# A change to a kernel

A Trainium2 kernel in raw Bass for eight cores. Each change is traced through the code before it is run; then its result is given, and at the end why.

## The inputs

From the reference program:

~~~python
D_MODEL = 2048
BATCH = 8
SEQ = 2048
DEPTH = 1
HEAD_DIM = 128
N_HEADS_SB = 8
N_HEADS_FOX = 8
D_SB = N_HEADS_SB * HEAD_DIM
D_FOX = N_HEADS_FOX * HEAD_DIM
D_FF = -(-8 * D_MODEL // (3 * 256)) * 256
Q_BLOCK = 128
RMS_EPS = 1e-6
SPLIT_SIZES = (D_SB, D_SB, D_SB, D_FOX, D_FOX, D_FOX, N_HEADS_FOX, D_MODEL, D_MODEL)
SPLIT_POINTS = (D_SB, 2 * D_SB, 3 * D_SB,
                3 * D_SB + D_FOX, 3 * D_SB + 2 * D_FOX, 3 * D_SB + 3 * D_FOX,
                3 * D_SB + 3 * D_FOX + N_HEADS_FOX,
                3 * D_SB + 3 * D_FOX + N_HEADS_FOX + D_MODEL)
D_IN = 3 * D_SB + 3 * D_FOX + N_HEADS_FOX + 2 * D_MODEL
kernel_name = "hybrid_stickbreak_forgetting_gated_block"
def setup_inputs(seed: int = 0) -> dict:
    key = jax.random.key(seed)
    ks = jax.random.split(key, 14)
    f32 = jnp.float32
    def dense(k, fan_in, fan_out):
        return jax.random.normal(k, (DEPTH, fan_in, fan_out), f32) * (fan_in ** -0.5)
    def gain(k):
        return 1.0 + 0.02 * jax.random.normal(k, (DEPTH, D_MODEL), f32)
    return {
        "x": jax.random.normal(ks[0], (BATCH, SEQ, D_MODEL), f32),
        "norm_mix_pre": gain(ks[1]),
        "norm_mix_post": gain(ks[2]),
        "w_in": dense(ks[3], D_MODEL, D_IN),
        "b_forget": 3.0 + 0.1 * jax.random.normal(ks[4], (DEPTH, N_HEADS_FOX), f32),
        "w_branch_sb": dense(ks[5], D_SB, D_MODEL),
        "w_branch_fox": dense(ks[6], D_FOX, D_MODEL),
        "w_out": dense(ks[7], D_MODEL, D_MODEL),
        "norm_ffn_pre": gain(ks[8]),
        "norm_ffn_post": gain(ks[9]),
        "w_ffn_gate": dense(ks[10], D_MODEL, D_FF),
        "w_ffn_up": dense(ks[11], D_MODEL, D_FF),
        "w_ffn_down": dense(ks[12], D_FF, D_MODEL),
    }
~~~

## The kernel

This version passes the check below. Parts that the changes do not touch are left out, as marked.

~~~python
import numpy as np
import ml_dtypes
from contextlib import ExitStack
import concourse.bass as bass
import concourse.mybir as mybir
from concourse.bass_utils import run_bass_kernel_spmd
F32 = mybir.dt.float32
BF16 = mybir.dt.bfloat16
AF = mybir.ActivationFunctionType
ALU = mybir.AluOpType
D = 2048
S = 2048
NH = 8
DH = 128
DFF = 5632
DIN = 10248
KC = D // 128
FC = DFF // 128
NB = S // 128
NCH = S // 512
EPS = 1e-6
SCALE = DH ** -0.5
COL_F = 6144
COL_GSB = 6152
COL_GFX = 8200
EPOCH = 30000
class Res:
    __slots__ = ("name", "w", "rs")
    def __init__(self, name):
        self.name = name
        self.w = None
        self.rs = {}
class DSem:
    __slots__ = ("sem", "count")
    def __init__(self, sem):
        self.sem = sem
        self.count = 0
class Eng:
    def __init__(self, kb, name):
        self.kb = kb
        self.name = name
        self.sem = kb.new_sem("e_" + name)
        self.own_sems = {self.sem}
        self.count = 0
        self.waited = {}
        self.prog = []
    def wait(self, ev):
        sem, val = ev
        if self.waited.get(sem, 0) >= val:
            return
        self.prog.append(("w", sem, val))
        self.waited[sem] = val
    def tick(self):
        if self.count >= EPOCH:
            self.sem = self.kb.new_sem("e_" + self.name)
            self.own_sems.add(self.sem)
            self.count = 0
        self.count += 1
        return (self.sem, self.count)
    def replay(self, eng):
        for it in self.prog:
            if it[0] == "w":
                eng.wait_ge(it[1], it[2])
            else:
                _, calls, sem, inc = it
                ins = None
                for meth, kw in calls:
                    ins = getattr(eng, meth)(**kw)
                    if inc == 16:
                        ins.then_inc(sem, 16)
                if inc == 1:
                    ins.then_inc(sem, 1)
class KB:
    def __init__(self, nc, stack):
# ... lines 75 to 82 left out
    def new_sem(self, name):
        self.nsem += 1
        return self.stack.enter_context(self.nc.semaphore(f"{name}_{self.nsem}"))
    def dsem(self, name):
        return DSem(self.new_sem("d_" + name))
    @staticmethod
    def _deps(reads, writes):
        evs = []
        for r in reads:
            if r.w is not None:
                evs.append(r.w)
        for r in writes:
            if r.w is not None:
                evs.append(r.w)
            for s, v in r.rs.items():
                evs.append((s, v))
        return evs
    @staticmethod
    def _commit(ev, reads, writes):
        s, v = ev
        for r in reads:
            if r.rs.get(s, 0) < v:
                r.rs[s] = v
        for r in writes:
            r.w = ev
            r.rs = {}
    def op(self, E, meth, kw, reads=(), writes=()):
        return self.group(E, [(meth, kw)], reads, writes)
    def group(self, E, calls, reads=(), writes=()):
        for ev in self._deps(reads, writes):
            if E is self.pe and ev[0] in E.own_sems:
                continue
            E.wait(ev)
        ev = E.tick()
        E.prog.append(("o", list(calls), ev[0], 1))
        self._commit(ev, reads, writes)
        return ev
    def dma(self, Q, ds, out, in_, reads=(), writes=()):
        return self.dma_multi(Q, ds, [(out, in_)], reads, writes)
    def dma_multi(self, Q, ds, pairs, reads=(), writes=()):
        for ev in self._deps(reads, writes):
            Q.wait(ev)
        Q.prog.append(("o", [("dma_start", dict(out=o, in_=i)) for o, i in pairs], ds.sem, 16))
        ds.count += 16 * len(pairs)
        ev = (ds.sem, ds.count)
        self._commit(ev, reads, writes)
        return ev
class Alloc:
    BASE = 16512
    LIMIT = 16512 + 212736
    def __init__(self, nc):
# ... lines 134 to 137 left out
        self.dead = []
    def mark(self):
        return self.top
    def release(self, m):
        keep = []
        for it in self.live:
            (self.dead if it[0] >= m else keep).append(it)
        self.live = keep
        self.top = m
    def kill(self, res):
        keep = []
        for it in self.live:
# ... lines 150 to 170 left out
class Filler:
    def __init__(self, items, nticks):
        self.items = list(items)
        self.left = max(1, nticks)
        self.credit = 0.0
    def tick(self):
        if self.items:
            self.credit += len(self.items) / max(1, self.left)
        self.left -= 1
        while self.credit >= 1.0 - 1e-9 and self.items:
            self.items.pop(0)()
            self.credit -= 1.0
    def burst(self, k):
        for _ in range(k):
            if self.items:
                self.items.pop(0)()
    def flush(self):
        while self.items:
            self.items.pop(0)()
class Slot:
    def __init__(self, kb, name, shape, dtype, dma=False):
        self.t = kb.al.alloc(name, shape, dtype)
        self.r = Res(name)
        kb.al.register(kb.al.last_off, kb.al.last_end, self.r)
        self.ds = kb.dsem(name) if dma else None
        self.kb = kb
        self.name = name
        self.off = kb.al.last_off
    def view(self, shape, dtype):
        kb = self.kb
        kb.al.n += 1
        return kb.nc.alloc_sbuf_tensor_at(f"{self.name}_v{kb.al.n}", shape, dtype, offset=self.off)
def build_nc(debug=None, upto=99):
    nc = bass.Bass("TRN2", target_bir_lowering=False)
    G = {}
    G["xT"] = nc.dram_tensor("xT", [D, S], F32, kind="ExternalInput").ap()
    G["wqkv_t"] = nc.dram_tensor("wqkv_t", [48, 128, KC, 128], F32, kind="ExternalInput").ap()
    G["wf_t"] = nc.dram_tensor("wf_t", [128, KC, 8], F32, kind="ExternalInput").ap()
    G["wg_t"] = nc.dram_tensor("wg_t", [32, 128, KC, 128], F32, kind="ExternalInput").ap()
    G["wb_t"] = nc.dram_tensor("wb_t", [KC, 128, 2 * NH, 128], F32, kind="ExternalInput").ap()
    G["wo_t"] = nc.dram_tensor("wo_t", [KC, 128, KC, 128], F32, kind="ExternalInput").ap()
    G["wfg_t"] = nc.dram_tensor("wfg_t", [FC, 128, KC, 128], F32, kind="ExternalInput").ap()
    G["wfu_t"] = nc.dram_tensor("wfu_t", [FC, 128, KC, 128], F32, kind="ExternalInput").ap()
    G["wfd_t"] = nc.dram_tensor("wfd_t", [KC, 128, FC, 128], F32, kind="ExternalInput").ap()
    G["gains_d"] = nc.dram_tensor("gains", [128, 4 * KC], F32, kind="ExternalInput").ap()
    G["bf_d"] = nc.dram_tensor("bfg", [128, 128], F32, kind="ExternalInput").ap()
    G["cbf_d"] = nc.dram_tensor("cbf", [128, 7 * 128], BF16, kind="ExternalInput").ap()
    G["cf_d"] = nc.dram_tensor("cf32", [128, 2 * 128], F32, kind="ExternalInput").ap()
    G["outT"] = nc.dram_tensor("outT", [D, S], F32, kind="ExternalOutput").ap()
    G["OTs"] = nc.dram_tensor("OTs", [2 * NH, DH, S], BF16).ap()
    G["mixs"] = nc.dram_tensor("mixs", [D, S], F32).ap()
    G["hs"] = nc.dram_tensor("hs", [D, S], F32).ap()
    G["ffs"] = nc.dram_tensor("ffs", [D, S], F32).ap()
    G["dbg"] = None
    if debug is not None:
        G["dbg"] = {k: nc.dram_tensor("dbg_" + k, shp, dt, kind="ExternalOutput").ap()
                    for k, (shp, dt) in debug.items()}
    with ExitStack() as top:
        arena = top.enter_context(nc.sbuf_tensor("arena", [128, 212736], mybir.dt.uint8))
        kb = KB(nc, top)
        kb.al = Alloc(nc)
        banks = []
        for i in range(8):
            t = top.enter_context(nc.psum_tensor(f"ps{i}", [128, 512], F32))
            banks.append((t, Res(f"ps{i}")))
        _emit(nc, kb, banks, G, upto)
        with nc.Block() as block:
            @block.sync
            def _(e):
                kb.sp.replay(e)
            @block.tensor
            def _(e):
                kb.pe.replay(e)
            @block.scalar
            def _(e):
                kb.act.replay(e)
            @block.vector
            def _(e):
                kb.dve.replay(e)
            @block.gpsimd
            def _(e):
                kb.pool.replay(e)
    return nc
def _emit(nc, kb, banks, G, upto):
    PE, ACT, DVE, POOL, SP = kb.pe, kb.act, kb.dve, kb.pool, kb.sp
    al = kb.al
    xT = G["xT"]
    wqkv_t, wf_t, wg_t, wb_t, wo_t = G["wqkv_t"], G["wf_t"], G["wg_t"], G["wb_t"], G["wo_t"]
    wfg_t, wfu_t, wfd_t = G["wfg_t"], G["wfu_t"], G["wfd_t"]
    gains_d, bf_d, cbf_d, cf_d, outT = G["gains_d"], G["bf_d"], G["cbf_d"], G["cf_d"], G["outT"]
    OTs, mixs, hs, ffs, dbg = G["OTs"], G["mixs"], G["hs"], G["ffs"], G["dbg"]
    final_events = []
    cbf = Slot(kb, "cbf", [128, 7 * 128], BF16, dma=True)
    cf = Slot(kb, "cf", [128, 2 * 128], F32, dma=True)
    gains = Slot(kb, "gains", [128, 4 * KC], F32, dma=True)
    bfg = Slot(kb, "bfg", [128, 128], F32, dma=True)
    kb.dma(SP, cbf.ds, cbf.t[:, :], cbf_d, writes=[cbf.r])
    kb.dma(SP, cf.ds, cf.t[:, :], cf_d, writes=[cf.r])
    kb.dma(SP, gains.ds, gains.t[:, :], gains_d, writes=[gains.r])
    kb.dma(SP, bfg.ds, bfg.t[:, :], bf_d, writes=[bfg.r])
    ones_bf = cbf.t[:, 0:128]
    negtri_bf = cbf.t[:, 128:256]
    negones_bf = cbf.t[:, 256:384]
    mstrict_bf = cbf.t[:, 384:512]
    mincl_bf = cbf.t[:, 512:640]
    zeros_bf = cbf.t[:, 640:768]
    ident_bf = cbf.t[:, 768:896]
    tri_f = cf.t[:, 0:128]
    ones_f = cf.t[:, 128:256]
    rstd2 = Slot(kb, "rstd2", [128, S], F32)
    rstdm = Slot(kb, "rstdm", [128, S], F32)
    m_u = al.mark()
    biasT = Slot(kb, "biasT", [128, NCH, NH, NB], F32)
    uT = Slot(kb, "uT", [128, KC, S], BF16)
    m_w = al.mark()
    wf32 = Slot(kb, "wf32", [128, KC, 8], F32, dma=True)
    wfb = Slot(kb, "wfb", [128, KC, 8], BF16)
    zf = Slot(kb, "zf", [128, 128], F32)
    tots = Slot(kb, "tots", [128, 128], F32)
    pre = Slot(kb, "pre", [128, 136], F32)
    cumL = Slot(kb, "cumL", [128, 128], F32)
    wst = [Slot(kb, f"wst{i}", [128, KC, 128], F32, dma=True) for i in range(3)]
    wbf = [[Slot(kb, f"wbf{s}_{j}", [128, KC, 128], BF16) for j in range(3)] for s in range(2)]
    def dump(name, src_ap, src_res, dst_ap=None):
        if dbg is None or name not in dbg:
            return
        ds = kb.dsem("dbg" + name)
        ev = kb.dma(SP, ds, dbg[name] if dst_ap is None else dst_ap, src_ap, reads=[src_res])
        final_events.append(ev)
    def finish():
        for ev in final_events:
            SP.wait(ev)
    def rstd_from_banks(bank_ids, dst_t, dst_r, col0, tmp):
        for i, bi in enumerate(bank_ids):
            bt, br = banks[bi]
            sl = slice(col0 + i * 512, col0 + (i + 1) * 512)
            kb.op(DVE, "tensor_scalar", dict(out=tmp.t[:, 0:512], in0=bt[:, :], scalar1=1.0 / D, scalar2=EPS,
                                             op0=ALU.mult, op1=ALU.add), writes=[br, tmp.r])
            kb.op(ACT, "activation", dict(out=tmp.t[:, 0:512], in_=tmp.t[:, 0:512], func=AF.Ln), writes=[tmp.r])
            kb.op(ACT, "activation", dict(out=dst_t[:, sl], in_=tmp.t[:, 0:512], func=AF.Exp, scale=-0.5),
                  reads=[tmp.r], writes=[dst_r])
    m0 = al.mark()
    xs = [Slot(kb, f"xs{i}", [128, S], F32, dma=True) for i in range(2)]
    sq = [Slot(kb, f"sq{i}", [128, S], BF16) for i in range(2)]
    rstd1 = Slot(kb, "rstd1", [128, S], F32)
    tmp = Slot(kb, "tmp1", [128, 512], F32)
    for c in range(KC):
        x = xs[c % 2]
        q = sq[c % 2]
        kb.dma(SP, x.ds, x.t[:, :], xT[c * 128:(c + 1) * 128, :], writes=[x.r])
        kb.op(ACT, "activation", dict(out=q.t[:, :], in_=x.t[:, :], func=AF.Square),
              reads=[x.r], writes=[q.r])
        for tc in range(NCH):
            bt, br = banks[tc]
            kb.op(PE, "matmul", dict(out=bt[:, :], lhsT=ones_bf, rhs=q.t[:, tc * 512:(tc + 1) * 512],
                                     start=(c == 0), stop=(c == KC - 1)),
                  reads=[q.r, cbf.r], writes=[br])
    rstd_from_banks([0, 1, 2, 3], rstd1.t, rstd1.r, 0, tmp)
    for c in range(KC):
        x = xs[c % 2]
        kb.dma(SP, x.ds, x.t[:, :], xT[c * 128:(c + 1) * 128, :], writes=[x.r])
        kb.op(DVE, "scalar_tensor_tensor", dict(out=uT.t[:, c, :], in0=x.t[:, :], scalar=gains.t[:, c:c + 1],
                                                in1=rstd1.t[:, :], op0=ALU.mult, op1=ALU.mult),
              reads=[x.r, gains.r, rstd1.r], writes=[uT.r])
    dump("rstd1", rstd1.t[:, :], rstd1.r)
    if dbg is not None and "uT" in dbg:
        dump("uT", uT.t[:, :, :], uT.r, dbg["uT"].rearrange("(c p) t -> p c t", p=128))
    al.release(m0)
    if upto <= 1:
        return finish()
    def stage2():
        m0 = al.mark()
        tots2, pre2, cumL2 = tots.t, pre.t, cumL.t
        kb.dma(SP, wf32.ds, wf32.t[:, :, :], wf_t, writes=[wf32.r])
        kb.op(DVE, "tensor_copy", dict(out=wfb.t[:, :, :], in_=wf32.t[:, :, :]), reads=[wf32.r], writes=[wfb.r])
        bF, rF = banks[4]
        for blk in range(NB):
            calls = [("matmul", dict(out=bF[:, blk * 8:(blk + 1) * 8], lhsT=uT.t[:, k, blk * 128:(blk + 1) * 128],
                                     rhs=wfb.t[:, k, :], start=(k == 0), stop=(k == KC - 1))) for k in range(KC)]
            kb.group(PE, calls, reads=[uT.r, wfb.r], writes=[rF])
        kb.op(DVE, "tensor_tensor", dict(out=zf.t[:, :], in0=bF[:, 0:128], in1=bfg.t[:, :], op=ALU.add),
              reads=[bfg.r], writes=[rF, zf.r])
        kb.op(ACT, "activation", dict(out=zf.t[:, :], in_=zf.t[:, :], func=AF.Exp, scale=-1.0), writes=[zf.r])
        kb.op(DVE, "tensor_scalar_add", dict(out=zf.t[:, :], in0=zf.t[:, :], scalar1=1.0), writes=[zf.r])
        kb.op(ACT, "activation", dict(out=zf.t[:, :], in_=zf.t[:, :], func=AF.Ln), writes=[zf.r])
        bW, rW = banks[5]
        bT, rT = banks[6]
        kb.op(PE, "matmul", dict(out=bW[:, 0:128], lhsT=tri_f, rhs=zf.t[:, :], start=True, stop=True),
              reads=[zf.r, cf.r], writes=[rW])
        kb.op(PE, "matmul", dict(out=bT[:, 0:128], lhsT=ones_f, rhs=zf.t[:, :], start=True, stop=True),
              reads=[zf.r, cf.r], writes=[rT])
        kb.op(DVE, "tensor_copy", dict(out=tots2[:, :], in_=bT[:, 0:128]), writes=[rT, tots.r])
        kb.op(DVE, "memset", dict(ap=pre2[:, 0:8], constant=0.0), writes=[pre.r])
        for blk in range(1, NB + 1):
            kb.op(DVE, "tensor_tensor", dict(out=pre2[:, blk * 8:(blk + 1) * 8], in0=pre2[:, (blk - 1) * 8:blk * 8],
                                             in1=tots2[:, (blk - 1) * 8:blk * 8], op=ALU.add),
                  reads=[tots.r], writes=[pre.r])
        kb.op(DVE, "tensor_tensor", dict(out=cumL2[:, :], in0=bW[:, 0:128], in1=pre2[:, 0:128], op=ALU.add),
              reads=[pre.r], writes=[rW, cumL.r])
        for c in range(NCH):
            for h in range(NH):
                pc = 4 * (c + 1) * 8 + h
                kb.op(DVE, "tensor_scalar", dict(out=biasT.t[:, c, h, :], in0=cumL.t[:, h:128:8],
                                                 scalar1=pre.t[:, pc:pc + 1], scalar2=None,
                                                 op0=ALU.subtract),
                      reads=[cumL.r, pre.r], writes=[biasT.r])
        dump("cumL", cumL2[:, :], cumL.r)
        if dbg is not None and "biasT" in dbg:
            dump("biasT", biasT.t[:, :, :, :].rearrange("p a b c -> p (a b c)"), biasT.r)
        al.release(m0)
    m0 = al.mark()
    qkv = []
    for par in range(2):
        q_ = Slot(kb, f"qT{par}", [128, S], BF16)
        k_ = Slot(kb, f"kT{par}", [128, S], BF16)
        v_ = Slot(kb, f"V{par}", [128, NB, 128], BF16)
        qkv.append((q_, k_, v_, None))
    VT = Slot(kb, "VT", [128, S], BF16)
    Eb = [Slot(kb, f"E{i}", [128, 512], F32) for i in range(2)]
    SPb = [Slot(kb, f"SP{i}", [128, 512], BF16) for i in range(4)]
    Wb = [Slot(kb, f"W{i}", [128, 512], BF16) for i in range(4)]
    Rb = [[Slot(kb, f"R{p}_{i}", [128, 512], BF16) for i in range(2)] for p in range(2)]
    rec = Slot(kb, "rec", [128, 512], F32)
    ocp = Slot(kb, "ocp", [128, 512], F32)
    Ost = [Slot(kb, f"Ost{i}", [128, 512], BF16, dma=True) for i in range(2)]
    OT_res = [[Res(f"OT{hh}_{c}") for c in range(NCH)] for hh in range(2 * NH)]
    cnt = {"w": 0, "p": 0, "z": 0, "o": 0}
    zb = [banks[2], banks[3], banks[4], banks[5]]
    pb = [banks[0], banks[1]]
    def load_head(hh, ws):
        br, h = divmod(hh, NH)
        casts = []
        for j in range(3):
            ci = br * 24 + j * 8 + h
            sl = wst[cnt["w"] % 3]
            cnt["w"] += 1
            kb.dma(SP, sl.ds, sl.t[:, :, :], wqkv_t[ci], writes=[sl.r])
            dst = wbf[ws][j]
            def cast(sl=sl, dst=dst):
                kb.op(DVE, "tensor_copy", dict(out=dst.t[:, :, :], in_=sl.t[:, :, :]), reads=[sl.r], writes=[dst.r])
            casts.append(cast)
        return casts
    def proj_items(ws, par):
        wq, wk, wv = wbf[ws]
        qT, kT, V, V2 = qkv[par]
        items = []
        def qk_item(wsl, dst, tc, sc):
            st_ = {}
            def f0():
                bt, br_ = pb[cnt["p"] % 2]
                cnt["p"] += 1
                st_["b"] = (bt, br_)
                kb.group(PE, [("matmul", dict(out=bt[:, :], lhsT=wsl.t[:, k, :],
                                              rhs=uT.t[:, k, tc * 512:(tc + 1) * 512],
                                              start=(k == 0), stop=False)) for k in range(KC // 2)],
                         reads=[wsl.r, uT.r], writes=[br_])
            def f1():
                bt, br_ = st_["b"]
                kb.group(PE, [("matmul", dict(out=bt[:, :], lhsT=wsl.t[:, k, :],
                                              rhs=uT.t[:, k, tc * 512:(tc + 1) * 512],
                                              start=False, stop=(k == KC - 1))) for k in range(KC // 2, KC)],
                         reads=[wsl.r, uT.r], writes=[br_])
                kb.op(DVE, "tensor_scalar", dict(out=dst.t[:, tc * 512:(tc + 1) * 512], in0=bt[:, :],
                                                 scalar1=sc, scalar2=None, op0=ALU.mult),
                      writes=[br_, dst.r])
            return [f0, f1]
        def vt_items():
            its = []
            for tc in range(NCH):
                its += qk_item(wv, VT, tc, 1.0)
            def tr(g):
                def f():
                    bt, br_ = pb[cnt["p"] % 2]
                    cnt["p"] += 1
                    btb = bt[:, :].bitcast(BF16)
                    kb.group(PE, [("transpose", dict(out=btb[:, j * 128:(j + 1) * 128],
                                                     in_=VT.t[:, (8 * g + j) * 128:(8 * g + j + 1) * 128],
                                                     identity=ident_bf)) for j in range(8)],
                             reads=[VT.r, cbf.r], writes=[br_])
                    kb.op(DVE, "tensor_copy", dict(out=V.t[:, 8 * g:8 * g + 8, :].rearrange("p a b -> p (a b)"),
                                                   in_=btb[:, 0:1024]), writes=[br_, V.r])
                return f
            its += [tr(0), tr(1)]
            return its
        for tc in range(NCH):
            items += qk_item(wk, kT, tc, 1.0)
        items += vt_items()
        for tc in range(NCH):
            items += qk_item(wq, qT, tc, SCALE)
        return items
    def store_O(hh, c, ost):
        kb.dma(SP, ost.ds, OTs[hh, :, c * 512:(c + 1) * 512], ost.t[:, :], reads=[ost.r],
               writes=[OT_res[hh][c]])
    def attn_sb(hh, par, filler):
        qT, kT, V, V2 = qkv[par]
        seq = []
        for c in range(NCH):
            blocks = list(range(4 * c + 3, -1, -1))
            for j, b in enumerate(blocks):
                seq.append((c, j, b, len(blocks)))
        N = len(seq)
        stt = {}
        ste = {}
        def A_pe(g):
            c, j, b, n = seq[g]
            o = max(0, 128 * (b - 4 * c))
            diag = b >= 4 * c
            zi = cnt["z"]
            cnt["z"] += 1
            bz, rz = zb[zi % 4]
            e, sp = Eb[zi % 2], SPb[zi % 4]
            stt[g] = (o, diag, bz, rz, sp, Wb[zi % 4])
            ste[g] = e
            if j == 0:
                bO, rO = banks[6 + c % 2]
                kb.op(PE, "matmul", dict(out=bO[:, :], lhsT=zeros_bf, rhs=uT.t[:, 0, 0:512], start=True, stop=True),
                      reads=[cbf.r, uT.r], writes=[rO])
                for R_ in Rb[c % 2]:
                    kb.op(POOL, "memset", dict(ap=R_.t[:, :], constant=0.0), writes=[R_.r])
            kb.op(PE, "matmul", dict(out=bz[:, o:512], lhsT=kT.t[:, b * 128:(b + 1) * 128],
                                     rhs=qT.t[:, c * 512 + o:(c + 1) * 512], start=True, stop=True),
                  reads=[kT.r, qT.r], writes=[rz])
# ... lines 493 to 504 left out
        def B1(g):
# ... lines 506 to 508 left out
            R = Rb[c % 2][j % 2]
# ... lines 510 to 553 left out
    def attn_fox(hh, par, filler):
# ... lines 555 to 560 left out
        N = len(seq)
        stt = {}
        zb2 = [banks[2], banks[3]]
        def A_pe(g):
            c, b, n = seq[g]
            o = max(0, 128 * (b - 4 * c))
            zi = cnt["z"]
            cnt["z"] += 1
            bz, rz = zb2[zi % 2]
            stt[g] = (o, bz, rz, Wb[zi % 4])
            if b == 0:
                (bO, rO), (bD, rD) = banks[4 + 2 * (c % 2)], banks[5 + 2 * (c % 2)]
                kb.group(PE, [("matmul", dict(out=bO[:, :], lhsT=zeros_bf, rhs=uT.t[:, 0, 0:512], start=True, stop=True)),
                              ("matmul", dict(out=bD[:, :], lhsT=zeros_bf, rhs=uT.t[:, 0, 0:512], start=True, stop=True))],
                         reads=[cbf.r, uT.r], writes=[rO, rD])
            kb.op(PE, "matmul", dict(out=bz[:, o:512], lhsT=kT.t[:, b * 128:(b + 1) * 128],
                                     rhs=qT.t[:, c * 512 + o:(c + 1) * 512], start=True, stop=True),
                  reads=[kT.r, qT.r], writes=[rz])
        def A_act(g):
            c, b, n = seq[g]
            o, bz, rz, p = stt[g]
            kb.op(ACT, "activation", dict(out=p.t[:, o:512], in_=bz[:, o:512], func=AF.Exp,
                                          bias=biasT.t[:, c, h, b:b + 1]),
                  reads=[biasT.r], writes=[rz, p.r])
            if b >= 4 * c:
                kb.op(POOL, "tensor_tensor", dict(out=p.t[:, o:o + 128], in0=p.t[:, o:o + 128],
                                                  in1=mincl_bf, op=ALU.mult),
                      reads=[cbf.r], writes=[p.r])
        def B(g):
            c, b, n = seq[g]
            o, bz, rz, p = stt.pop(g)
            (bO, rO), (bD, rD) = banks[4 + 2 * (c % 2)], banks[5 + 2 * (c % 2)]
            last = (b == n - 1)
            kb.group(PE, [("matmul", dict(out=bO[:, o:512], lhsT=V.t[:, b, :], rhs=p.t[:, o:512],
                                          start=False, stop=last, skip_group_check=True)),
                          ("matmul", dict(out=bD[:, o:512], lhsT=ones_bf, rhs=p.t[:, o:512],
                                          start=False, stop=last, skip_group_check=True))],
                     reads=[V.r, p.r, cbf.r], writes=[rO, rD])
            if last:
                ost = Ost[cnt["o"] % 2]
                cnt["o"] += 1
                kb.op(ACT, "activation", dict(out=rec.t[:, :], in_=bD[:, :], func=AF.Copy), writes=[rD, rec.r])
                kb.op(DVE, "tensor_copy", dict(out=ocp.t[:, :], in_=bO[:, :]), writes=[rO, ocp.r])
                kb.op(DVE, "reciprocal", dict(out=rec.t[:, :], in_=rec.t[:, :]), writes=[rec.r])
                kb.op(DVE, "tensor_tensor", dict(out=ost.t[:, :], in0=ocp.t[:, :], in1=rec.t[:, :], op=ALU.mult),
                      reads=[rec.r, ocp.r], writes=[ost.r])
                store_O(hh, c, ost)
        for g in range(min(2, N)):
            A_pe(g)
# ... lines 610 to 612 left out
            if g + 1 < N:
                A_act(g + 1)
            B(g)
            if g + 2 < N:
                A_pe(g + 2)
            filler.tick()
    heads = list(range(2 * NH)) if upto >= 4 else G.get("dbg_heads", [0, 8])
    for cst in load_head(heads[0], 0):
        cst()
    if len(heads) > 1:
        for cst in load_head(heads[1], 1):
            cst()
    for it in proj_items(0, 0):
        it()
    stage2()
    for i, hh in enumerate(heads):
        items = proj_items((i + 1) % 2, (i + 1) % 2) if i + 1 < len(heads) else []
        if i + 2 < len(heads):
            casts = load_head(heads[i + 2], i % 2)
            items[8:8] = casts
        filler = Filler(items, 40)
        if hh < NH:
            attn_sb(hh, i % 2, filler)
        else:
            attn_fox(hh, i % 2, filler)
        filler.flush()
    if dbg is not None and "OT" in dbg:
        ds = kb.dsem("dbgOT")
        allr = [OT_res[hh][c] for hh in heads for c in range(NCH)]
        for hh in heads:
            ev = kb.dma(SP, ds, dbg["OT"][hh], OTs[hh], reads=allr)
        final_events.append(ev)
    al.release(m_w)
    if upto <= 3:
        return finish()
    TH = 1024
    NQ = S // 512
    mix_res = [[Res(f"mix{c}_{q}") for q in range(NQ)] for c in range(KC)]
    h_res = [[Res(f"h{c}_{q}") for q in range(NQ)] for c in range(KC)]
    ff_res = [[Res(f"ff{c}_{q}") for q in range(NQ)] for c in range(KC)]
    nofill = Filler([], 1)
    def stat_mm(bi, sq_ap, sq_res, c):
        sb_t, sb_r = banks[bi]
        kb.op(PE, "matmul", dict(out=sb_t[:, :], lhsT=ones_bf, rhs=sq_ap, start=(c == 0), stop=(c == KC - 1)),
              reads=[sq_res, cbf.r], writes=[sb_r])
    def wview(w, c0, kc):
        return w[:, c0:c0 + 128].rearrange("(k p) c -> p k c", p=128)
    def hpass_items(hf, sbank0):
        xh = [Slot(kb, f"xh{i}", [128, 512], F32, dma=True) for i in range(2)]
# ... lines 662 to 665 left out
        items = []
        def mk(c, tc, n):
            def f():
                q = 2 * hf + tc
                tsl = slice(q * 512, (q + 1) * 512)
                xx, mm, hh_, qq = xh[n % 2], mh[n % 2], hst[n % 2], sqh[n % 3]
                kb.dma(SP, xx.ds, xx.t[:, :], xT[c * 128:(c + 1) * 128, tsl], writes=[xx.r])
                kb.dma(SP, mm.ds, mm.t[:, :], mixs[c * 128:(c + 1) * 128, tsl], reads=[mix_res[c][q]], writes=[mm.r])
                kb.op(DVE, "scalar_tensor_tensor", dict(out=hh_.t[:, :], in0=mm.t[:, :], scalar=gains.t[:, KC + c:KC + c + 1],
                                                        in1=rstdm.t[:, tsl], op0=ALU.mult, op1=ALU.mult),
                      reads=[mm.r, gains.r, rstdm.r], writes=[hh_.r])
                kb.op(POOL, "tensor_tensor", dict(out=hh_.t[:, :], in0=hh_.t[:, :], in1=xx.t[:, :], op=ALU.add),
                      reads=[xx.r], writes=[hh_.r])
                kb.dma(POOL, hh_.ds, hs[c * 128:(c + 1) * 128, tsl], hh_.t[:, :], reads=[hh_.r], writes=[h_res[c][q]])
                kb.op(ACT, "activation", dict(out=qq.t[:, :], in_=hh_.t[:, :], func=AF.Square),
                      reads=[hh_.r], writes=[qq.r])
                if pend:
                    stat_mm(*pend.pop(0))
                pend.append((sbank0 + tc, qq.t[:, :], qq.r, c))
# ... lines 685 to 690 left out
        def fin():
            while pend:
                stat_mm(*pend.pop(0))
# ... lines 694 to 696 left out
        items = []
        def mk(c, tc, n):
            def f():
                q = 2 * hf + tc
                tsl = slice(q * 512, (q + 1) * 512)
                x = hl[n % nbuf]
                kb.dma(SP, x.ds, x.t[:, :], hs[c * 128:(c + 1) * 128, tsl], reads=[h_res[c][q]], writes=[x.r])
                kb.op(DVE, "scalar_tensor_tensor", dict(out=u2.t[:, c, tc * 512:(tc + 1) * 512], in0=x.t[:, :],
                                                        scalar=gains.t[:, 2 * KC + c:2 * KC + c + 1],
                                                        in1=rstd2.t[:, tsl], op0=ALU.mult, op1=ALU.mult),
                      reads=[x.r, gains.r, rstd2.r], writes=[u2.r])
# ... lines 708 to 718 left out
        items = []
        def mk(c, tc, n):
            def f():
                q = 2 * hf + tc
                tsl = slice(q * 512, (q + 1) * 512)
                hh_, ff_, oo = hl[n % nbuf], fl[n % nbuf], ot[n % nbuf]
                kb.dma(SP, hh_.ds, hh_.t[:, :], hs[c * 128:(c + 1) * 128, tsl], reads=[h_res[c][q]], writes=[hh_.r])
                kb.dma(SP, ff_.ds, ff_.t[:, :], ffs[c * 128:(c + 1) * 128, tsl], reads=[ff_res[c][q]], writes=[ff_.r])
                kb.op(DVE, "scalar_tensor_tensor", dict(out=oo.t[:, :], in0=ff_.t[:, :],
                                                        scalar=gains.t[:, 3 * KC + c:3 * KC + c + 1],
                                                        in1=rstd3.t[:, tc * 512:(tc + 1) * 512], op0=ALU.mult, op1=ALU.mult),
                      reads=[ff_.r, gains.r, rstd3.r], writes=[oo.r])
                kb.op(POOL, "tensor_tensor", dict(out=oo.t[:, :], in0=oo.t[:, :], in1=hh_.t[:, :], op=ALU.add),
                      reads=[hh_.r], writes=[oo.r])
                ev = kb.dma(POOL, oo.ds, outT[c * 128:(c + 1) * 128, tsl], oo.t[:, :], reads=[oo.r])
                final_events.append(ev)
# ... lines 735 to 760 left out
        def castA(c, j):
            sl = pendA.pop((c, j))
            dst = wg[c % 2][j]
            kb.op(DVE, "tensor_copy", dict(out=dst.t[:, :, :], in_=sl.t[:, :, :]), reads=[sl.r], writes=[dst.r])
# ... lines 765 to 815 left out
        def fillB(c):
            sl = wst[c % 3]
            kb.dma(SP, sl.ds, sl.t[:, :, :], wo_t[c], writes=[sl.r])
        def castB(c):
            sl = wst[c % 3]
            kb.op(DVE, "tensor_copy", dict(out=wo[c % 2].t[:, :, :], in_=sl.t[:, :, :]), reads=[sl.r], writes=[wo[c % 2].r])
# ... lines 822 to 877 left out
    def GATEUP(hf, filler):
# ... lines 879 to 896 left out
        for f in range(FC):
# ... lines 898 to 917 left out
            filler.tick()
    def DOWN(hf, filler, tc_outer=False):
        t0 = hf * TH
        wst = [Slot(kb, f"wstD{i}", [128, KC, 128], F32, dma=True) for i in range(3)]
# ... lines 922 to 941 left out
        def loadD(c):
            fillD(c)
            castD()
# ... lines 945 to 991 left out
    u2i = u2_items(0, u2, nbuf=6)
    for it in u2i:
        it()
    al.release(mB)
    hp_items, hp_fin = hpass_items(1, 6)
    fill = Filler(hp_items, FC)
    GATEUP(0, fill)
    fill.flush()
    hp_fin()
    rstd_from_banks([6, 7], rstd2.t, rstd2.r, TH, tmpD)
    al.release(mB)
    fill = Filler(u2_items(1, u2), KC)
    DOWN(0, fill)
    fill.flush()
    al.release(mB)
    fill = Filler(final_items(0, rstd3[0]), FC)
    GATEUP(1, fill)
    fill.flush()
    al.release(mB)
    mD = al.mark()
    fbufs_dummy = None
    DOWN(1, nofill, tc_outer=True)
    finish()
def _consts():
    j = np.arange(128)[:, None]
    s = np.arange(128)[None, :]
    cb = np.concatenate([
        np.ones((128, 128)),
        -(j >= s).astype(np.float64),
        -np.ones((128, 128)),
        (j < s).astype(np.float64),
        (j <= s).astype(np.float64),
        np.zeros((128, 128)),
        np.eye(128),
    ], axis=1).astype(ml_dtypes.bfloat16)
    cfm = np.concatenate([(j <= s).astype(np.float32), np.ones((128, 128), np.float32)], axis=1)
    return np.ascontiguousarray(cb), np.ascontiguousarray(cfm)
def make_in_maps(inputs, cores):
    cb, cfm = _consts()
    g = np.stack([np.asarray(inputs[k], np.float32)[0] for k in
                  ("norm_mix_pre", "norm_mix_post", "norm_ffn_pre", "norm_ffn_post")])
    gains = np.ascontiguousarray(g.reshape(4, KC, 128).transpose(2, 0, 1).reshape(128, 4 * KC))
    bfg = np.ascontiguousarray(np.broadcast_to(
        np.tile(np.asarray(inputs["b_forget"], np.float32)[0], NB)[None, :], (128, 128)))
    def tiles(w):
        w = np.asarray(w, np.float32)
        K_, N_ = w.shape
        return np.ascontiguousarray(w.reshape(K_ // 128, 128, N_ // 128, 128).transpose(2, 1, 0, 3))
    w_in = np.asarray(inputs["w_in"], np.float32)[0]
    wb = np.concatenate([tiles(np.asarray(inputs["w_branch_sb"], np.float32)[0]),
                         tiles(np.asarray(inputs["w_branch_fox"], np.float32)[0])], axis=2)
    shared = {
        "wqkv_t": tiles(w_in[:, 0:6144]),
        "wf_t": np.ascontiguousarray(w_in[:, COL_F:COL_F + 8].reshape(KC, 128, 8).transpose(1, 0, 2)),
        "wg_t": tiles(w_in[:, COL_GSB:COL_GSB + 4096]),
        "wb_t": np.ascontiguousarray(wb),
        "wo_t": tiles(np.asarray(inputs["w_out"], np.float32)[0]),
        "wfg_t": tiles(np.asarray(inputs["w_ffn_gate"], np.float32)[0]),
        "wfu_t": tiles(np.asarray(inputs["w_ffn_up"], np.float32)[0]),
        "wfd_t": tiles(np.asarray(inputs["w_ffn_down"], np.float32)[0]),
        "gains": gains, "bfg": bfg, "cbf": cb, "cf32": cfm,
    }
    x = np.asarray(inputs["x"], np.float32)
    maps = []
    for b in cores:
        m = dict(shared)
        m["xT"] = np.ascontiguousarray(x[b].T)
        maps.append(m)
    return maps
def kernel(**inputs):
    nc = build_nc()
    in_maps = make_in_maps(inputs, list(range(8)))
    res = run_bass_kernel_spmd(nc, in_maps, core_ids=list(range(8)))
    out = np.stack([np.ascontiguousarray(np.asarray(r["outT"], np.float32).T) for r in res.results])
    return out
~~~

## The check

Each version is built for the chip and then run in the instruction-level simulator with its race detector on. The run must end, and the outputs must be finite and agree with the reference within bounds. A version can fail by a data race, a semaphore race, a deadlock, NaN or inf, wrong values, a read of memory that it has not written, or a refusal by the build. The simulator fills memory that was never written with NaN and refuses most reads of bytes that still belong to an earlier tile.

## Change 1, to the kernel above

~~~diff
--- before.py
+++ after.py
@@ -215,7 +215,9 @@
     G["gains_d"] = nc.dram_tensor("gains", [128, 4 * KC], F32, kind="ExternalInput").ap()
     G["bf_d"] = nc.dram_tensor("bfg", [128, 128], F32, kind="ExternalInput").ap()
     G["cbf_d"] = nc.dram_tensor("cbf", [128, 7 * 128], BF16, kind="ExternalInput").ap()
-    G["cf_d"] = nc.dram_tensor("cf32", [128, 2 * 128], F32, kind="ExternalInput").ap()
+    G["cf_d"] = nc.dram_tensor("cf32", [128, 2 * 128 + 1], F32, kind="ExternalInput").ap()
+    G["x"] = nc.dram_tensor("x", [S, D], F32, kind="ExternalInput").ap()
+    G["grow"] = nc.dram_tensor("grow", [1, 128, D], F32, kind="ExternalInput").ap()
     G["outT"] = nc.dram_tensor("outT", [D, S], F32, kind="ExternalOutput").ap()
     G["OTs"] = nc.dram_tensor("OTs", [2 * NH, DH, S], BF16).ap()
     G["mixs"] = nc.dram_tensor("mixs", [D, S], F32).ap()
@@ -261,7 +263,7 @@
     OTs, mixs, hs, ffs, dbg = G["OTs"], G["mixs"], G["hs"], G["ffs"], G["dbg"]
     final_events = []
     cbf = Slot(kb, "cbf", [128, 7 * 128], BF16, dma=True)
-    cf = Slot(kb, "cf", [128, 2 * 128], F32, dma=True)
+    cf = Slot(kb, "cf", [128, 2 * 128 + 1], F32, dma=True)
     gains = Slot(kb, "gains", [128, 4 * KC], F32, dma=True)
     bfg = Slot(kb, "bfg", [128, 128], F32, dma=True)
     kb.dma(SP, cbf.ds, cbf.t[:, :], cbf_d, writes=[cbf.r])
@@ -277,11 +279,18 @@
     ident_bf = cbf.t[:, 768:896]
     tri_f = cf.t[:, 0:128]
     ones_f = cf.t[:, 128:256]
+    eps_f = cf.t[:, 256:257]
+    xn, grow = G["x"], G["grow"]
     rstd2 = Slot(kb, "rstd2", [128, S], F32)
     rstdm = Slot(kb, "rstdm", [128, S], F32)
     m_u = al.mark()
     biasT = Slot(kb, "biasT", [128, NCH, NH, NB], F32)
     uT = Slot(kb, "uT", [128, KC, S], BF16)
+    uTr = [uT.r] + [Res(f"uT_{i}") for i in range(1, NB)]
+    def uT_out(i):
+        return uT.t[:, :, i * 128:(i + 1) * 128]
+    def uTs(k, a, b):
+        return uT.t[:, k, a:b]
     m_w = al.mark()
     wf32 = Slot(kb, "wf32", [128, KC, 8], F32, dma=True)
     wfb = Slot(kb, "wfb", [128, KC, 8], BF16)
@@ -309,83 +318,87 @@
             kb.op(ACT, "activation", dict(out=tmp.t[:, 0:512], in_=tmp.t[:, 0:512], func=AF.Ln), writes=[tmp.r])
             kb.op(ACT, "activation", dict(out=dst_t[:, sl], in_=tmp.t[:, 0:512], func=AF.Exp, scale=-0.5),
                   reads=[tmp.r], writes=[dst_r])
-    m0 = al.mark()
-    xs = [Slot(kb, f"xs{i}", [128, S], F32, dma=True) for i in range(2)]
-    sq = [Slot(kb, f"sq{i}", [128, S], BF16) for i in range(2)]
-    rstd1 = Slot(kb, "rstd1", [128, S], F32)
-    tmp = Slot(kb, "tmp1", [128, 512], F32)
-    for c in range(KC):
-        x = xs[c % 2]
-        q = sq[c % 2]
-        kb.dma(SP, x.ds, x.t[:, :], xT[c * 128:(c + 1) * 128, :], writes=[x.r])
-        kb.op(ACT, "activation", dict(out=q.t[:, :], in_=x.t[:, :], func=AF.Square),
-              reads=[x.r], writes=[q.r])
-        for tc in range(NCH):
-            bt, br = banks[tc]
-            kb.op(PE, "matmul", dict(out=bt[:, :], lhsT=ones_bf, rhs=q.t[:, tc * 512:(tc + 1) * 512],
-                                     start=(c == 0), stop=(c == KC - 1)),
-                  reads=[q.r, cbf.r], writes=[br])
-    rstd_from_banks([0, 1, 2, 3], rstd1.t, rstd1.r, 0, tmp)
-    for c in range(KC):
-        x = xs[c % 2]
-        kb.dma(SP, x.ds, x.t[:, :], xT[c * 128:(c + 1) * 128, :], writes=[x.r])
-        kb.op(DVE, "scalar_tensor_tensor", dict(out=uT.t[:, c, :], in0=x.t[:, :], scalar=gains.t[:, c:c + 1],
-                                                in1=rstd1.t[:, :], op0=ALU.mult, op1=ALU.mult),
-              reads=[x.r, gains.r, rstd1.r], writes=[uT.r])
-    dump("rstd1", rstd1.t[:, :], rstd1.r)
-    if dbg is not None and "uT" in dbg:
-        dump("uT", uT.t[:, :, :], uT.r, dbg["uT"].rearrange("(c p) t -> p c t", p=128))
-    al.release(m0)
-    if upto <= 1:
-        return finish()
-    def stage2():
-        m0 = al.mark()
-        tots2, pre2, cumL2 = tots.t, pre.t, cumL.t
-        kb.dma(SP, wf32.ds, wf32.t[:, :, :], wf_t, writes=[wf32.r])
-        kb.op(DVE, "tensor_copy", dict(out=wfb.t[:, :, :], in_=wf32.t[:, :, :]), reads=[wf32.r], writes=[wfb.r])
-        bF, rF = banks[4]
-        for blk in range(NB):
-            calls = [("matmul", dict(out=bF[:, blk * 8:(blk + 1) * 8], lhsT=uT.t[:, k, blk * 128:(blk + 1) * 128],
-                                     rhs=wfb.t[:, k, :], start=(k == 0), stop=(k == KC - 1))) for k in range(KC)]
-            kb.group(PE, calls, reads=[uT.r, wfb.r], writes=[rF])
-        kb.op(DVE, "tensor_tensor", dict(out=zf.t[:, :], in0=bF[:, 0:128], in1=bfg.t[:, :], op=ALU.add),
-              reads=[bfg.r], writes=[rF, zf.r])
-        kb.op(ACT, "activation", dict(out=zf.t[:, :], in_=zf.t[:, :], func=AF.Exp, scale=-1.0), writes=[zf.r])
-        kb.op(DVE, "tensor_scalar_add", dict(out=zf.t[:, :], in0=zf.t[:, :], scalar1=1.0), writes=[zf.r])
-        kb.op(ACT, "activation", dict(out=zf.t[:, :], in_=zf.t[:, :], func=AF.Ln), writes=[zf.r])
-        bW, rW = banks[5]
-        bT, rT = banks[6]
-        kb.op(PE, "matmul", dict(out=bW[:, 0:128], lhsT=tri_f, rhs=zf.t[:, :], start=True, stop=True),
-              reads=[zf.r, cf.r], writes=[rW])
-        kb.op(PE, "matmul", dict(out=bT[:, 0:128], lhsT=ones_f, rhs=zf.t[:, :], start=True, stop=True),
-              reads=[zf.r, cf.r], writes=[rT])
-        kb.op(DVE, "tensor_copy", dict(out=tots2[:, :], in_=bT[:, 0:128]), writes=[rT, tots.r])
-        kb.op(DVE, "memset", dict(ap=pre2[:, 0:8], constant=0.0), writes=[pre.r])
-        for blk in range(1, NB + 1):
-            kb.op(DVE, "tensor_tensor", dict(out=pre2[:, blk * 8:(blk + 1) * 8], in0=pre2[:, (blk - 1) * 8:blk * 8],
-                                             in1=tots2[:, (blk - 1) * 8:blk * 8], op=ALU.add),
-                  reads=[tots.r], writes=[pre.r])
-        kb.op(DVE, "tensor_tensor", dict(out=cumL2[:, :], in0=bW[:, 0:128], in1=pre2[:, 0:128], op=ALU.add),
-              reads=[pre.r], writes=[rW, cumL.r])
-        for c in range(NCH):
-            for h in range(NH):
-                pc = 4 * (c + 1) * 8 + h
-                kb.op(DVE, "tensor_scalar", dict(out=biasT.t[:, c, h, :], in0=cumL.t[:, h:128:8],
-                                                 scalar1=pre.t[:, pc:pc + 1], scalar2=None,
-                                                 op0=ALU.subtract),
-                      reads=[cumL.r, pre.r], writes=[biasT.r])
-        dump("cumL", cumL2[:, :], cumL.r)
-        if dbg is not None and "biasT" in dbg:
-            dump("biasT", biasT.t[:, :, :, :].rearrange("p a b c -> p (a b c)"), biasT.r)
-        al.release(m0)
-    m0 = al.mark()
     qkv = []
     for par in range(2):
         q_ = Slot(kb, f"qT{par}", [128, S], BF16)
         k_ = Slot(kb, f"kT{par}", [128, S], BF16)
         v_ = Slot(kb, f"V{par}", [128, NB, 128], BF16)
         qkv.append((q_, k_, v_, None))
-    VT = Slot(kb, "VT", [128, S], BF16)
+        if par == 0:
+            VT = Slot(kb, "VT", [128, S], BF16)
+            m_q = al.mark()
+            xs = [Slot(kb, f"xs{i}", [128, D], F32, dma=True) for i in range(3)]
+            ut = [Slot(kb, f"ut{i}", [128, D], BF16) for i in range(2)]
+            g1 = Slot(kb, "g1", [128, D], F32, dma=True)
+            sqj = Slot(kb, "sqj", [128, D], BF16)
+            rs1 = Slot(kb, "rs1", [128, 64], F32)
+            al.release(m_q)
+    m_qend = al.mark()
+    OT_res = [[Res(f"OT{hh}_{c}") for c in range(NCH)] for hh in range(2 * NH)]
+    cnt = {"w": 0, "p": 0, "z": 0, "o": 0}
+    zb = [banks[2], banks[3], banks[4], banks[5]]
+    pb = [banks[0], banks[1]]
+    tsem0 = [kb.dsem(f"ta{i}") for i in range(NB)]
+    rs1r = [Res(f"rs1_{i}") for i in range(NB)]
+    def xload(i):
+        kb.dma(SP, xs[i % 3].ds, xs[i % 3].t[:, :], xn[i * 128:(i + 1) * 128, :], writes=[xs[i % 3].r])
+    def front_block(i):
+        x, u = xs[i % 3], ut[i % 2]
+        kb.op(ACT, "activation", dict(out=sqj.t[:, :], in_=x.t[:, :], func=AF.Square, accum_out=rs1.t[:, i:i + 1]),
+              reads=[x.r], writes=[sqj.r, rs1r[i]])
+        kb.op(ACT, "activation", dict(out=rs1.t[:, 16 + i:17 + i], in_=rs1.t[:, i:i + 1], func=AF.Ln, scale=1.0 / D,
+                                      bias=eps_f), reads=[cf.r], writes=[rs1r[i]])
+        kb.op(ACT, "activation", dict(out=rs1.t[:, 32 + i:33 + i], in_=rs1.t[:, 16 + i:17 + i], func=AF.Exp, scale=-0.5),
+              writes=[rs1r[i]])
+        kb.op(DVE, "scalar_tensor_tensor", dict(out=u.t[:, :], in0=x.t[:, :], scalar=rs1.t[:, 32 + i:33 + i],
+                                                in1=g1.t[:, :], op0=ALU.mult, op1=ALU.mult),
+              reads=[x.r, rs1r[i], g1.r], writes=[u.r])
+        if i + 3 < NB:
+            xload(i + 3)
+        for ev in kb._deps([u.r], [uTr[i]]):
+            SP.wait(ev)
+        ds = tsem0[i]
+        SP.prog.append(("o", [("dma_start_transpose", dict(out=uT_out(i), in_=u.t[:, :]))], ds.sem, 16))
+        ds.count += 16
+        kb._commit((ds.sem, ds.count), [u.r], [uTr[i]])
+    bF, rF = banks[4]
+    def f_block(blk):
+        calls = [("matmul", dict(out=bF[:, blk * 8:(blk + 1) * 8], lhsT=uTs(k, blk * 128, (blk + 1) * 128),
+                                 rhs=wfb.t[:, k, :], start=(k == 0), stop=(k == KC - 1))) for k in range(KC)]
+        kb.group(PE, calls, reads=[uTr[blk], wfb.r], writes=[rF])
+    def gate_items():
+        tots2, pre2, cumL2 = tots.t, pre.t, cumL.t
+        def g0():
+            kb.op(DVE, "tensor_tensor", dict(out=zf.t[:, :], in0=bF[:, 0:128], in1=bfg.t[:, :], op=ALU.add),
+                  reads=[bfg.r], writes=[rF, zf.r])
+            kb.op(ACT, "activation", dict(out=zf.t[:, :], in_=zf.t[:, :], func=AF.Exp, scale=-1.0), writes=[zf.r])
+            kb.op(DVE, "tensor_scalar_add", dict(out=zf.t[:, :], in0=zf.t[:, :], scalar1=1.0), writes=[zf.r])
+            kb.op(ACT, "activation", dict(out=zf.t[:, :], in_=zf.t[:, :], func=AF.Ln), writes=[zf.r])
+        def g1_():
+            bt, br_ = pb[cnt["p"] % 2]
+            cnt["p"] += 1
+            kb.op(PE, "matmul", dict(out=bt[:, 0:128], lhsT=tri_f, rhs=zf.t[:, :], start=True, stop=True),
+                  reads=[zf.r, cf.r], writes=[br_])
+            kb.op(PE, "matmul", dict(out=bt[:, 128:256], lhsT=ones_f, rhs=zf.t[:, :], start=True, stop=True),
+                  reads=[zf.r, cf.r], writes=[br_])
+            kb.op(DVE, "tensor_copy", dict(out=tots2[:, :], in_=bt[:, 128:256]), writes=[br_, tots.r])
+            kb.op(DVE, "memset", dict(ap=pre2[:, 0:8], constant=0.0), writes=[pre.r])
+            for blk in range(1, NB + 1):
+                kb.op(DVE, "tensor_tensor", dict(out=pre2[:, blk * 8:(blk + 1) * 8], in0=pre2[:, (blk - 1) * 8:blk * 8],
+                                                 in1=tots2[:, (blk - 1) * 8:blk * 8], op=ALU.add),
+                      reads=[tots.r], writes=[pre.r])
+            kb.op(DVE, "tensor_tensor", dict(out=cumL2[:, :], in0=bt[:, 0:128], in1=pre2[:, 0:128], op=ALU.add),
+                  reads=[pre.r], writes=[br_, cumL.r])
+        def g2_(c):
+            def f():
+                for h in range(NH):
+                    pc = 4 * (c + 1) * 8 + h
+                    kb.op(DVE, "tensor_scalar", dict(out=biasT.t[:, c, h, :], in0=cumL.t[:, h:128:8],
+                                                     scalar1=pre.t[:, pc:pc + 1], scalar2=None,
+                                                     op0=ALU.subtract),
+                          reads=[cumL.r, pre.r], writes=[biasT.r])
+            return f
+        return g0, [g1_] + [g2_(c) for c in range(NCH)]
     Eb = [Slot(kb, f"E{i}", [128, 512], F32) for i in range(2)]
     SPb = [Slot(kb, f"SP{i}", [128, 512], BF16) for i in range(4)]
     Wb = [Slot(kb, f"W{i}", [128, 512], BF16) for i in range(4)]
@@ -393,18 +406,21 @@
     rec = Slot(kb, "rec", [128, 512], F32)
     ocp = Slot(kb, "ocp", [128, 512], F32)
     Ost = [Slot(kb, f"Ost{i}", [128, 512], BF16, dma=True) for i in range(2)]
-    OT_res = [[Res(f"OT{hh}_{c}") for c in range(NCH)] for hh in range(2 * NH)]
-    cnt = {"w": 0, "p": 0, "z": 0, "o": 0}
-    zb = [banks[2], banks[3], banks[4], banks[5]]
-    pb = [banks[0], banks[1]]
-    def load_head(hh, ws):
+    def load_head(hh, ws, early=False):
         br, h = divmod(hh, NH)
         casts = []
         for j in range(3):
             ci = br * 24 + j * 8 + h
             sl = wst[cnt["w"] % 3]
             cnt["w"] += 1
-            kb.dma(SP, sl.ds, sl.t[:, :, :], wqkv_t[ci], writes=[sl.r])
+            if early:
+                if j == 0:
+                    xload(0)
+                    xload(1)
+                    xload(2)
+                    kb.dma(SP, g1.ds, g1.t[:, :], grow[0], writes=[g1.r])
+                    kb.dma(SP, wf32.ds, wf32.t[:, :, :], wf_t, writes=[wf32.r])
+            kb.dma(ACT if early else SP, sl.ds, sl.t[:, :, :], wqkv_t[ci], writes=[sl.r])
             dst = wbf[ws][j]
             def cast(sl=sl, dst=dst):
                 kb.op(DVE, "tensor_copy", dict(out=dst.t[:, :, :], in_=sl.t[:, :, :]), reads=[sl.r], writes=[dst.r])
@@ -423,13 +439,13 @@
                 kb.group(PE, [("matmul", dict(out=bt[:, :], lhsT=wsl.t[:, k, :],
                                               rhs=uT.t[:, k, tc * 512:(tc + 1) * 512],
                                               start=(k == 0), stop=False)) for k in range(KC // 2)],
-                         reads=[wsl.r, uT.r], writes=[br_])
+                         reads=[wsl.r] + uTr[4 * tc:4 * tc + 4], writes=[br_])
             def f1():
                 bt, br_ = st_["b"]
                 kb.group(PE, [("matmul", dict(out=bt[:, :], lhsT=wsl.t[:, k, :],
                                               rhs=uT.t[:, k, tc * 512:(tc + 1) * 512],
                                               start=False, stop=(k == KC - 1))) for k in range(KC // 2, KC)],
-                         reads=[wsl.r, uT.r], writes=[br_])
+                         reads=[wsl.r] + uTr[4 * tc:4 * tc + 4], writes=[br_])
                 kb.op(DVE, "tensor_scalar", dict(out=dst.t[:, tc * 512:(tc + 1) * 512], in0=bt[:, :],
                                                  scalar1=sc, scalar2=None, op0=ALU.mult),
                       writes=[br_, dst.r])
@@ -616,17 +632,35 @@
             if g + 2 < N:
                 A_pe(g + 2)
             filler.tick()
-    heads = list(range(2 * NH)) if upto >= 4 else G.get("dbg_heads", [0, 8])
-    for cst in load_head(heads[0], 0):
+    heads = list(range(2 * NH))
+    c0 = load_head(heads[0], 0, early=True)
+    c1 = None
+    its = proj_items(0, 0)
+    kits, vits, qits = its[0:8], its[8:18], its[18:26]
+    for i in range(NB):
+        front_block(i)
+        if i == 1:
+            kb.op(DVE, "tensor_copy", dict(out=wfb.t[:, :, :], in_=wf32.t[:, :, :]), reads=[wf32.r], writes=[wfb.r])
+        if i == 3:
+            for cst in c0:
+                cst()
+            c1 = load_head(heads[1], 1)
+        if i % 4 == 3:
+            tc = i // 4
+            for b_ in range(4 * tc, 4 * tc + 4):
+                f_block(b_)
+            for it in kits[2 * tc:2 * tc + 2] + vits[2 * tc:2 * tc + 2] + qits[2 * tc:2 * tc + 2]:
+                it()
+    for it in vits[8:10]:
+        it()
+    for cst in c1:
         cst()
-    if len(heads) > 1:
-        for cst in load_head(heads[1], 1):
-            cst()
-    for it in proj_items(0, 0):
-        it()
-    stage2()
+    g0_, gits = gate_items()
+    g0_()
     for i, hh in enumerate(heads):
         items = proj_items((i + 1) % 2, (i + 1) % 2) if i + 1 < len(heads) else []
+        if i == 0:
+            items[4:4] = gits
         if i + 2 < len(heads):
             casts = load_head(heads[i + 2], i % 2)
             items[8:8] = casts
@@ -1024,7 +1058,8 @@
         np.zeros((128, 128)),
         np.eye(128),
     ], axis=1).astype(ml_dtypes.bfloat16)
-    cfm = np.concatenate([(j <= s).astype(np.float32), np.ones((128, 128), np.float32)], axis=1)
+    cfm = np.concatenate([(j <= s).astype(np.float32), np.ones((128, 128), np.float32),
+                          np.full((128, 1), EPS, np.float32)], axis=1)
     return np.ascontiguousarray(cb), np.ascontiguousarray(cfm)
 def make_in_maps(inputs, cores):
     cb, cfm = _consts()
@@ -1049,6 +1084,7 @@
         "wfg_t": tiles(np.asarray(inputs["w_ffn_gate"], np.float32)[0]),
         "wfu_t": tiles(np.asarray(inputs["w_ffn_up"], np.float32)[0]),
         "wfd_t": tiles(np.asarray(inputs["w_ffn_down"], np.float32)[0]),
+        "grow": np.ascontiguousarray(np.broadcast_to(g[0:1, None, :], (1, 128, D))),
         "gains": gains, "bfg": bfg, "cbf": cb, "cf32": cfm,
     }
     x = np.asarray(inputs["x"], np.float32)
@@ -1056,6 +1092,7 @@
     for b in cores:
         m = dict(shared)
         m["xT"] = np.ascontiguousarray(x[b].T)
+        m["x"] = np.ascontiguousarray(x[b])
         maps.append(m)
     return maps
 def kernel(**inputs):
~~~

### Trace

1. The diff, in order.
- DRAM: `cf32` grows to 257 columns; new inputs `x` [S, D] and `grow` [1,128,D].
- `cf` slot grows by 4 bytes per partition; new `eps_f` column 256.
- `uTr`: 16 resources, `uTr[0]` being `uT.r`, the others bare `Res`.
- The old front (xT loads, ones-matmul statistics on banks 0-3) and `stage2` go. `xs` (3), `ut` (2), `g1`, `sqj`, `rs1` are allocated after `VT`, then `al.release(m_q)`; `qT1, kT1, V1` and the attention buffers follow.
- `front_block`, `f_block` (bank 4) and `gate_items` (banks 0/1) are new; 16 semaphores `ta{i}`.
- `load_head(early=True)` issues weight loads from ACT.
- Projections read `uTr[4*tc:4*tc+4]`. The driver interleaves front and projections; gate items enter head 0's filler.
- Host: EPS column, `grow`, `x`.

2. New inputs. `cfm` becomes 128+128+1 = 257 columns, matching `cf`. `grow` is `g[0:1, None, :]` broadcast to (1,128,2048), so `grow[0]` is [128, 2048], matching `g1`. `x[b]` is [2048, 2048]; `xn[i*128:(i+1)*128, :]` fits `xs`. All three names are in the map.

3. Front arithmetic, block 0. ACT squares `xs0` into `sqj` and accumulates into `rs1[:,0]`; Ln takes scale 1/D and bias `eps_f`, written by the `cf` DMA and listed in `reads=[cf.r]`; Exp with -0.5 gives the reciprocal root in column 32. Block 15 uses columns 15, 31 and 47, below 64. DVE multiplies by that column and by `g1` into `ut0`. The per-block `rs1r[i]` carries each same-engine step and the ACT-to-DVE handoff. The column is a per-partition scalar, and partitions are tokens here, so the scale is right. This closes on `reads=[x.r, rs1r[i], g1.r]`.

4. Transposes. SP waits on `kb._deps([u.r], [uTr[i]])`, so `u` is complete, then transposes [128,2048] bf16 into `uT[:, :, i*128:(i+1)*128]`, [128,16,128]. It is 2-byte, goes to SBUF, and is issued from SP, as the Trainium skill's DMA page requires. That page also says two transposing streams corrupt each other; every transpose here is on SP, one stream. Each has its own semaphore reaching 16 once. Exact lowering of the 3-D output is not visible, but nothing printed contradicts it. One small question is whether the 257-column `cf` leaves later offsets aligned to 32 bytes; the `alloc` lines are left out, so it stays open.

5. `xs` reuse. `xload(0..2)` precede `front_block(0)`. `front_block(0)` then issues `xload(3)` into `xs0`; `writes=[xs0.r]` waits on the ACT and DVE readers of block 0. The last load is at i = 12 (block 15 into `xs0`). `ut0` at block 2 waits on the transpose of block 0 through `u.r`. Closed by `_commit((ds.sem, ds.count), [u.r], [uTr[i]])`.

6. Projections and deadlock. At i = 3, casts of head 0 are traced, head 1 loads go on SP behind transpose 3, then `f_block(0..3)` and the tc = 0 items. Head 1's load into `wst0` waits for a DVE cast that waits for an ACT-issued DMA with no wait before it; no cycle. Each tc reads `uTr[4tc..4tc+3]`, exactly the blocks it streams. The two V transposes follow tc = 3. `V`, `kT` and `qT` are all written before attention reads them.

7. Gates. `f_block` fills 16×8 columns of bank 4 sequentially; each group finishes before the next `start`. `g0` reads it with `writes=[rF, zf.r]`, so a later score matmul into bank 4 waits. `g1_` does two fp32 matmuls into one bank at disjoint columns, each a whole group by itself, so the second's bit clear loses no data. `biasT` is first needed at head 8, long after head 0's filler flushes. Closed.

8. The overlay, with offsets from `m_q`. Front: `xs0..2` 0-24576, `ut0` 24576-28672, `ut1` 28672-32768, `g1` 32768-40960, `sqj` 40960-45056, `rs1` after that. After `al.release(m_q)` the same bytes are given out again: `qT1, kT1, V1` 0-12288, `E` 12288-16384, `SP` 16384-20480, `W` 20480-24576, the four `R` 24576-28672, `rec` and `ocp` 28672-32768, `Ost` 32768-34816. So the four `R` tiles sit on `ut0`.

9. Does the new owner inherit the old owner's events? In the unchanged front, `al.release(m0)` came after all front operations had been traced, so events existed when later slots registered. Now the new slots are constructed before any `front_block` call: `xs0.r.w` is None and `rs` is empty then. `Slot.__init__` calls `register` once, at construction. Its body is left out, but `Res` has only `("name", "w", "rs")`, and `_deps` consults only `r.w` and `r.rs` of the listed resources, never the allocator. Whatever is copied at registration is an empty history, and front operations later commit to `u.r`, not to `R_.r`.

10. Are overlaid writers ordered anyway? `qT1`/`kT1`/`V1` are written by DVE after PE projections of head 1; these come after PE's wait for transpose 15, which waited for `stt` 15, which itself followed ACT's Square. `E` by ACT needs a score matmul, which waits for `kT.r`, hence for tc = 3's evacuation, hence `uTr[15]`. `ost` in the fox path follows PE results likewise. These are covered transitively; the left-out `attn_sb` writers of `SP` and `W` are not judged.

11. The Pool writer is different. In `A_pe(0)`, j = 0: `kb.op(POOL, "memset", dict(ap=R_.t[:, :], constant=0.0), writes=[R_.r])`. Its only resource is `R_.r`, with no event. The printed front puts nothing on POOL: its DMAs are on SP and ACT, its compute on ACT, DVE and PE. These memsets therefore stand first in Pool's printed stream, with no wait emitted. Being traced after the PE zeroing matmul gives no order, since engines run independently and synchronize only by semaphores (the Trainium skill's architecture page). Pool may clear `R0_0` and `R0_1`, bytes 24576-26624, at time zero.

12. Against that, DVE writes all of `ut0` at blocks 0, 2, ..., 14, and SP's transposes read it. No chain joins Pool's first memset to any of them. If the memset runs early, `ut0` of block 14 overwrites the zeros, and `R = Rb[c % 2][j % 2]` later starts from normalized activations; run midway, it would corrupt a block of `uT`. Same bytes, two engines, a write on each side, no wait.

13. Ranking. The forecast is a data race on `ut0` / `R0_*`, met on every schedule because the ordering is absent from the program, and seen as early as block 0's DVE write. Wrong running sums in head 0 would be the consequence behind it. The open alignment and transpose-lowering points are only possible, and rank below.

Verdict before the run: it fails with a data race (chance of passing: 6 in 100).

### Result

The version failed with a data race.

~~~text
RaceCondition: Single-core race (core 0)
WRITE(ut0_31_73) without proper synchronization with prior op WRITE(R0_0_49_91) which is Pool instruction #5, but this WRITE is only synchronized with Pool instructions through #4.
Prior Instruction I-34710 :  PL Memset out=[dt.bfloat16@R0_0_49_91_set:[[512, 128], [1, 512]]] mode=Const constant=0  update:S[e_pool_4]++1
Current Instruction I-29490 : DVE TensorScalarPtr out=[dt.bfloat16@ut0_31_73_set:[[2048, 128], [1, 2048]]] in=[dt.float32@xs0_28_70_set:[[2048, 128], [1, 2048]], dt.float32@rs1_35_77_set+32:[[64, 128], [1, 1]], dt.float32@g1_33_75_set:[[2048, 128], [1, 2048]]] op0=AluOpType.mult reverse0=False op1=AluOpType.mult reverse1=False apply_transpose=False is_tensor_scalar_addr=False is_scalar_tensor_tensor=True is_tensor_tensor_scan=False negate_second_output=False  update:S[e_dve_3]++1
~~~

## Trying a fix

Steps 9, 11 and 12 hold: prior I-34710, Pool instruction #5, is the `R0_0` memset; current I-29490 is DVE's `ut0` write, ordered only through Pool #4. One repair is to hand the front's events, once traced, to every slot laid over its bytes.

~~~diff
--- before.py
+++ after.py
@@ -652,4 +652,8 @@
             for it in kits[2 * tc:2 * tc + 2] + vits[2 * tc:2 * tc + 2] + qits[2 * tc:2 * tc + 2]:
                 it()
+    front_evs = kb._deps([], [s.r for s in xs + ut + [g1, sqj]] + rs1r)
+    for s in list(qkv[1][:3]) + Eb + SPb + Wb + Rb[0] + Rb[1] + [rec, ocp] + Ost:
+        for sem, v in front_evs:
+            s.r.rs[sem] = max(s.r.rs.get(sem, 0), v)
     for it in vits[8:10]:
         it()
~~~

The first writer of each overlaid slot now waits for the front's last loads, ACT and DVE operations and transposes, so Pool's memsets follow every use of `ut0`. All those events are traced earlier and wait on nothing in attention, so no cycle arises; no slot or semaphore is added. The race stopped the run early, so the 3-D transpose output, the alignment behind the 257-column `cf` and left-out allocator code remain unproved. They are the main risk. Chance of passing: 82 in 100.

The patched version passed the check.

The pass confirms that the copied events cure the race, in the simulator; the patched version was not run on a chip. The list is wider than the bytes ask: `R0_0` overlays only `ut0`, yet also waits for `g1`, `sqj` and block 15. `rs1` is left as it was: its events go to `rs1r`, while its `Slot` registered `rs1.r`. No slot in the patch's list lies over it, since it starts at byte 45056 from `m_q` and `Ost` ends at 34816. What a later slot over it would inherit rests on the left-out allocator lines.

## Why change 1 failed

The deciding rule comes from the code: an overlaid slot can inherit only events already committed when it is registered. The body of `register` is left out, so this reading of it rests on `Res`, `_deps` and the result. Before the change, the attention slots were constructed after the traced front and its `al.release(m0)`; the change constructs them before any `front_block` call.

On a chip the results could be harmed: the Trainium skill's architecture page says engines synchronize only by semaphores, so an early memset could be overwritten by later `ut0` blocks before `attn_sb` takes the zeros up (left-out lines; not run).

The trace in hindsight. The forecast was right. Steps 8, 9 and 11 decided it together, and they hold. Step 13 named block 0's DVE write as the earliest sighting; the `+32` on the `rs1` operand confirms it, since block 0 reads column 32.

Step 9 rested partly on the left-out `register`; the result bears it out. Step 10 left the `SP` and `W` writers unjudged, and the message does not settle them; the patched version gives those slots the front's events as well. Step 4's alignment and transpose-lowering doubts are settled for the build and simulator alone, by the patched version, which leaves both as they were.

To carry over. When a change moves a release and the construction of overlaying slots ahead of the tracing of the old tiles' operations, check that each new first writer is still ordered after the old accesses, by a wait of its own or through a chain of waits. Look first at an engine with no earlier work in the printed program, such as Pool here.
